# A change to a kernel

A Trainium2 kernel in raw Bass. Each change is traced through the code before it is run; then its result is given, and at the end why.

## The inputs

From the reference program:

~~~python
D_MODEL = 1024
BATCH = 1
SEQ = 512
DEPTH = 1
CHUNK = 64
N_META = 16
Q_BLOCK = 128
HEAD_DIM = 64
N_HEADS_FOX = 8
N_HEADS_SB = 8
WIDTH_FOX = N_HEADS_FOX * HEAD_DIM
WIDTH_SB = N_HEADS_SB * HEAD_DIM
D_FF = 2816
CONV_WIDTH = 3
EPS = 1e-6
SPLIT_SIZES = (WIDTH_FOX, WIDTH_FOX, WIDTH_FOX, N_HEADS_FOX,
               WIDTH_SB, WIDTH_SB, WIDTH_SB, D_MODEL, D_MODEL)
PROJ_WIDTH = sum(SPLIT_SIZES)
SPLIT_POINTS = tuple(sum(SPLIT_SIZES[:i + 1]) for i in range(len(SPLIT_SIZES) - 1))
PLE_DIM = 256
GLA_HEADS = 4
GLA_DK = 128
GLA_DV = 256
GLA_LOWRANK = 16
GLA_TAU = 16.0
GLA_CHUNK = 64
DSA_HEADS = 8
DSA_LATENT = 128
IDX_HEADS = 8
IDX_DIM = 64
TOPK_MAX = 256
REL_BUCKETS = 32
REL_MAX_DIST = 128
IN_SIZES = (
    GLA_HEADS * GLA_DK,
    GLA_HEADS * GLA_DK,
    GLA_HEADS * GLA_DV,
    GLA_HEADS * GLA_DV,
    GLA_LOWRANK,
    DSA_HEADS * DSA_LATENT,
    DSA_LATENT,
    IDX_HEADS * IDX_DIM,
    IDX_DIM,
    IDX_HEADS,
    2 * D_MODEL,
)
def setup_inputs(seed=0):
    out = dict(first_inputs(seed))
    for name, value in second_inputs(seed + 1).items():
        if name != "x":
            out[name + "_2"] = value
    return out
def setup_inputs(seed=0):
    import zlib
    import numpy as np
    out = dict(_drawn_inputs(seed))
    spreads = {}
    factors = {'conv_b': 3.174,
     'ffn1_norm_2': 4.269,
     'mix_norm_2': 2.676,
     'gla_alpha_b_2': 7.122,
     'gla_out_norm_2': 6.235,
     'ckv_norm_2': 8.0,
     'ffn2_norm_2': 5.075,
     'ple_norm_2': 8.0}
    for name, (base, spread) in spreads.items():
        noise = np.random.default_rng([zlib.crc32(name.encode()), seed]).standard_normal(out[name].shape)
        drawn = base * np.exp(spread * noise) if base else spread * noise
        out[name] = __import__('jax').numpy.asarray(drawn.astype(out[name].dtype))
    for name, factor in factors.items():
        out[name] = (out[name] * factor).astype(out[name].dtype)
    return out
~~~

## The kernel

This version passes the check below. Parts that the changes do not touch are left out, as marked.

~~~python
import math
from contextlib import ExitStack
import numpy as np
import concourse.bass as bass
from concourse import mybir
F32 = mybir.dt.float32
F32R = mybir.dt.float32r
I32 = mybir.dt.int32
ALU = mybir.AluOpType
ACT = mybir.ActivationFunctionType
AX = mybir.AxisListType
P = 128
D = 1024
KC = D // P
META = 16
SEQ = 512
T1 = SEQ + META
# ... lines 18 to 21 left out
HALF = 256
XROW = 576
BANK = 512
FF = 2816
FC = FF // P
EPS = 1e-6
NEG = -1e30
UT = 16
# ... lines 30 to 35 left out
U_WOUT = U_O + 4
U_UP = U_WOUT + 4
U_DOWN = U_UP + FC
U_END1 = U_DOWN + FC // 2
U_PLEP = U_END1
U_F1I = U_PLEP + 1
U_F1O = U_F1I + FC
U_GQK = U_F1O + FC // 2
U_GV = U_GQK + 4
# ... lines 45 to 55 left out
U_PLEG = U_F2O + FC // 2
U_END = U_PLEG + 4
(G_PRE, G_MIX, G_FFN, G_POST, G_F1, G_MIX2, G_GLA, G_F2, G_PLE, G_FIN) = range(0, 80, 8)
# ... lines 59 to 63 left out
C_N = C_BF + 1
# ... lines 65 to 90 left out
def chunk_pairs(w):
    v = w.reshape(2, P, KC, P).transpose(1, 2, 0, 3)
    return [np.ascontiguousarray(v).reshape(1, P, UT * P)]
# ... lines 94 to 100 left out
def columns(v):
    return np.asarray(v).reshape(-1, P).T
def layout(v):
    w = v["w_in"][0]
    units = std_units(w, run_of(0, 8)) + row_units(w, 1024)
    units += std_units(w, run_of(1544, 8)) + row_units(w, 2568)
# ... lines 107 to 113 stand in the diff
    units += pairs_up(v["ffn1_w_in_2"][0]) + down_units(v["ffn1_w_out_2"][0])
    w = v["mix_w_in_2"][0]
    units += std_units(w, run_of(0, 8)) + row_units(w, 1024) + row_units(w, 1536)
    blank = np.zeros((D, 24), np.float32)
    narrow = [w[:, 4112:4240], w[:, 4752:4824], blank, w[:, 3072:3088], blank[:, 0:16]]
    units += std_units(np.concatenate(narrow, axis=1), run_of(0, 2))
# ... lines 120 to 128 left out
    stream = np.concatenate(units)
# ... lines 130 to 135 left out
    cvec = np.concatenate([columns(a) for a in gains] + [columns(v["ckv_norm_2"][0]), columns(v["gla_alpha_b_2"][0])]
                          + [columns(v["conv_w"][0][t]) for t in range(3)] + [columns(v["conv_b"][0]), bf], axis=1)
    ident, masks, gmask, onehot = shape_constants()
    corners = [np.tile(m, (8, 1)) for m in (masks[0:META, P:P + META], masks[0:META, 2 * P:2 * P + META].T)]
    fw = np.concatenate([fw] + corners, axis=1)
    return {"wstream": stream, "h0": h0, "fw": fw, "cvec": cvec,
            "alpha_w": v["gla_alpha_w_2"][0], "rel_bias": v["rel_bias_2"],
            "p2": np.ascontiguousarray(v["p_2"][0, 0].T.reshape(2, P, SEQ).transpose(1, 0, 2)),
            "ident_c": ident, "masks_c": masks, "gmask_c": gmask, "onehot_c": onehot}
def build(nc, wstream, h0, fw, cvec, alpha_w, rel_bias, p2, ident_c, masks_c, gmask_c, onehot_c, out):
    n_units = wstream.shape[0]
    with ExitStack() as ctx:
        signals = {}
        def sig(name):
            if name not in signals:
                signals[name] = ctx.enter_context(nc.semaphore(name))
            return signals[name]
        place = {"at": 16512}
        def at(name, shape, dt=F32, offset=None):
            size = int(np.prod(shape[1:])) * 4
            if offset is None:
                offset = place["at"]
                place["at"] += (size + 31) // 32 * 32
            return nc.alloc_sbuf_tensor_at(name, list(shape), dt, offset=offset)
# ... lines 160 to 166 stand in the diff
        arena = place["at"]
        place["at"] += 2 * FC * SEQ * 4
        ident = at("ident", [P, P])
        masks_at = place["at"]
        masks = at("masks", [P, 3 * P + META])
        cv = at("cv", [P, C_N])
        per = at("per", [P, 48])
        small = per[:, 42:45]
        madd_tail = at("madd_tail", [P, META], F32R, offset=place["at"] - 4 * 48)
        madds_tail = at("madds_tail", [P, META], F32R, offset=place["at"] - 4 * 48 + 4 * META)
        ident_r = at("ident_r", [P, P], F32R)
        temp = place["at"]
        room = 229368 - temp
# ... lines 180 to 185 stand in the diff
        one_col = small[:, 0:1]
        neg_col = small[:, 1:2]
        eps_col = small[:, 2:3]
        half_col = per[:, 45:46]
        ps = ctx.enter_context(nc.psum_tensor("ps", [P, 8 * BANK], F32))
        regions = ps[:].rearrange("p (r c) -> p r c", c=2 * BANK)
        LO = BANK - HALF
        def chunks1(b, n=2):
            return regions[:, 2 * b:2 * b + n, LO:LO + TN]
        def bank(i, n=1):
            return ps[:, i * BANK:(i + n) * BANK]
# ... lines 197 to 213 left out
        fw0 = at("fw0", [P, KC * 8 + 2 * META], offset=temp + 4 * T1 + 64)
# ... lines 215 to 344 left out
        SBI = [None]
# ... lines 346 to 349 left out
        STAGE1 = [(0, 1), (2, 3), (4, 5), (0, 1), (2, 3), (4, 5), (6, 7), (0, 1), (2, 3)]
# ... lines 351 to 412 left out
        def stick_places(n, to):
            src = o_bank(n)
            head, i, _ = SBI[n][0]
# ... lines 416 to 422 left out
        def o_region(m, side):
            return ((0, 1), (3, 2))[m % 2][side]
        def gr_bank(c):
            return bank((3, 2, 7, 6)[c] if c < 4 else 7)
# ... lines 427 to 435 stand in the diff
            return bank(2 * (i % 2), 2)
        def glao_at(q):
            return (2, 3, 0, 2)[q]
        GR_IN_STEP = (1, 3, 3, 3, 3, 3, 2, 2, 2, 1, 1, 0, 0, 1, 1, 2, 2, 1, 1, 0, 0, 0, 1, 1, 1, 2, 2, 1, 0, 0, 0,
# ... lines 440 to 443 left out
        def gr_chunks_after(q):
            last = gr_tiles_by(q - 1) if q else UT - 1
            return [c for c in range(1, 8) if last < KC * (c + 1) <= gr_tiles_by(q)]
# ... lines 447 to 457 left out
        def norm_places(n):
            T, at_ = NORMS[n]
# ... lines 460 to 463 left out
        up0, f1, f2 = U_UP % 2, U_F1I % 2, U_F2I % 2
        NORMS = [(T1, 2), (TN, 2 * up0), (TN, 2 * (1 - up0)), (SEQ, 2 * (1 - f1)), (SEQ, 2 * (1 - f1) + 1),
# ... lines 466 to 476 left out
            return sum(6 if e in LAST_BY_PE else 7 for e in range(1, n))
        def hview(k):
            return h[:, k, META:T1]
# ... lines 480 to 489 stand in the diff
                    sp.dma_start(raw[b][:], wstream[bass.ds(i * 2 + b, 1)].rearrange("u p n -> (u p) n")
                                 ).then_inc(sig(f"raw_ready{b}"), 16)
            if n_units % 2:
                sp.wait_ge(sig("lo_done"), n_units - 2)
                sp.dma_start(raw[0][:], wstream[n_units - 1]).then_inc(sig("raw_ready0"), 16)
            for j, half in [(j + e, half) for j in (0, 2) for half in range(2) for e in range(2)]:
                cols = slice(half * BANK, (half + 1) * BANK)
                sp.wait_ge(sig("out_odd" if j % 2 else "out_even"), 2 * (j // 2) + half + 1)
                sp.dma_start(out[0, j * P:(j + 1) * P, cols], outb[j][:, cols]).then_inc(sig("stored"), 16)
            sp.wait_ge(sig("stored"), 128)
        @block.gpsimd
        def _(pool):
            def low_part(b, q, w=BANK):
# ... lines 503 to 519 stand in the diff
                    if u in HI_FIRST and q < 3:
                        pool.wait_ge(sig("hi_first"), 3 * HI_FIRST.index(u) + q + 1)
                    elif q == 0 or u in HI_FIRST:
                        pool.wait_ge(sig("hi_done"), u + 1)
                    for e in range(n):
                        ins = low_part(u % 2, q * n + e, w)
                    if q == 3:
                        ins.then_inc(sig("lo_done"), 1)
                    elif u in QUARTERED:
                        ins.then_inc(sig("lo_first"), 1)
            def low_pairs(first, last):
                with pool.Fori(first, last) as i:
                    for b in range(2):
                        pool.wait_ge(sig("hi_done"), i * 2 + (b + 1))
                        for q in range(3):
                            low_part(b, q)
                        low_part(b, 3).then_inc(sig("lo_done"), 1)
# ... lines 537 to 552 left out
        def _(act):
            step = Count(act, sig("act_step"))
            norms, roots = [1], [1]
            def weights_hi(b, pair, first=False):
# ... lines 557 to 559 left out
                nc.scalar.copy(whi[b][:], raw[b][:]).then_inc(sig("hi_done"), 1)
            def hi_of(u):
                if u < n_units:
                    weights_hi(u % 2, u // 2, u < 2)
            def hi_quarter(u, q):
                b, cols = u % 2, slice(q * BANK, (q + 1) * BANK)
# ... lines 566 to 569 left out
                if q == 3:
                    ins.then_inc(sig("hi_done"), 1)
            def hi_piece(u, q):
                b, cols = u % 2, slice(q * BANK, (q + 1) * BANK)
# ... lines 574 to 576 left out
                nc.scalar.copy(whi[b][:, cols], raw[b][:, cols]).then_inc(sig("hi_first" if q < 3 else "hi_done"), 1)
            def rsqrt_of(total, share):
# ... lines 579 to 581 left out
                nc.scalar.activation(y, total, ACT.Ln, bias=eps_col, scale=share).then_inc(sig("log_done"), 1)
                act.wait_ge(sig("log_done"), n + 1)
                nc.scalar.activation(y, y, ACT.Exp, scale=-0.5).then_inc(sig("root_done"), 1)
            def squares(view, T, wait_source, late):
# ... lines 586 to 598 left out
                total, _ = norm_places(n)
                rsqrt_of(total, 1.0 / D)
            def split_x(turn, x, T, next_weights):
                for k in range(KC):
                    act.wait_ge(sig("nt_ready"), turn * KC + k + 1)
                    nc.scalar.copy(x[:, k, 0:T], nt[k % 3][:, 0:T]).then_inc(sig("xhi_ready"), 1)
                    if k == 1:
                        hi_of(next_weights)
            def raw_x(gain, source, before, chunks=range(KC), view=hview, xh=x2hi, squared=sqa):
                for k in chunks:
                    act.wait_ge(sig(source), before(k))
                    nc.scalar.activation(xh[:, k, 0:view(k).shape[-1]], view(k), ACT.Copy,
                                         scale=cv[:, gain + k:gain + k + 1]).then_inc(sig("xhi_ready"), 1)
                    nc.scalar.activation(squared[:, k, :], view(k), ACT.Square).then_inc(sig("sq_done"), 1)
            def folded_root(n):
# ... lines 614 to 644 stand in the diff
            act.wait_ge(sig("half"), 1)
            nc.scalar.copy(qkf[:, 0, :], regions[:, STAGE1[0][0] // 2, LO:LO + T1]).then_inc(sig("q_raw"), 1)
            act.wait_ge(sig("total_done"), 1)
            nc.scalar.activation(rt[:], regions[:, 3, LO:LO + T1], ACT.Ln, bias=eps_col, scale=1.0 / D
                                 ).then_inc(sig("log_done"), 1)
            act.wait_ge(sig("log_done"), 1)
            nc.scalar.activation(rt[:], rt[:], ACT.Exp, scale=-0.5).then_inc(sig("root_done"), 1)
            hi_of(2)
# ... lines 653 to 656 left out
            hi_of(3)
            hi_of(4)
# ... lines 659 to 847 left out
            def hi_after_ple(q):
                u, cols = U_F1I + 1, slice(q * BANK, (q + 1) * BANK)
# ... lines 850 to 1156 left out
            for j in (1, 3):
                for half in range(2):
                    cols = slice(half * BANK, (half + 1) * BANK)
# ... lines 1160 to 1163 left out
        def _(dve):
            step = Count(dve, sig("dve_step"))
            norms, roots = [1], [1]
            vec = nc.vector
            def add_square(n, k):
                T, _ = NORMS[n]
# ... lines 1170 to 1174 left out
            def refined(total, share, done=None):
                n = roots[0]
                roots[0] += 1
                T = total.shape[-1]
                y, a = root[n % 2][:, 0:T], sum_place(T)
                m = root_m1[:] if T == TN else root_m[:, 0:T]
                dve.wait_ge(sig("log_done"), n + 1)
# ... lines 1182 to 1195 left out
            def norm():
                total, _ = norm_places(norms[0])
                norms[0] += 1
                return refined(total, 1.0 / D)
            def raw_low(gain, k, base, view=hview, xh=x2hi, xl=x2lo):
                T = view(k).shape[-1]
                dve.wait_ge(sig("xhi_ready"), base + k + 1)
                vec.scalar_tensor_tensor(out=xl[:, k, 0:T], in0=view(k), scalar=cv[:, gain + k:gain + k + 1],
                                         in1=xh[:, k, 0:T].bitcast(F32), op0=ALU.mult, op1=ALU.subtract
                                         ).then_inc(sig("x_ready"), 1)
# ... lines 1206 to 1221 left out
            def make_x(view, gain, T, base, xh, xl, scale, other):
                for k in range(KC + 1):
                    if k == 2:
                        other()
                    if k < KC:
                        if k >= 3:
                            dve.wait_ge(sig("x_ready"), base + k - 2)
# ... lines 1229 to 1231 left out
                    if k >= 1:
                        dve.wait_ge(sig("xhi_ready"), base + k)
                        vec.tensor_tensor(xl[:, k - 1, 0:T], nt[(k - 1) % 3][:, 0:T],
                                          xh[:, k - 1, 0:T].bitcast(F32), ALU.subtract
                                          ).then_inc(sig("x_ready"), 1)
            def add_normed(gain, T, first_token, base, mix, low):
                scale = norm()
                for k in range(KC):
                    if k >= 3:
                        dve.wait_ge(sig("res_ready"), base + k - 2)
                    step.up(vec.scalar_tensor_tensor(out=nt[k % 3][:, 0:T], in0=mix[:, k, 0:T],
                                                     scalar=cv[:, gain + k:gain + k + 1], in1=scale,
                                                     op0=ALU.mult, op1=ALU.mult))
                    if k >= 1:
                        low(k - 1)
                    step.wait()
# ... lines 1248 to 1261 stand in the diff
                dve.wait_ge(sig("sq_done"), k + 1)
# ... lines 1263 to 1268 stand in the diff
            step.up(vec.tensor_tensor(x_tail[:], h[:, :, TAIL], gains, ALU.mult))
            dve.wait_ge(sig("log_done"), 1)
            step.up(vec.tensor_scalar(one_m[:], regions[:, 3, LO:LO + T1], -0.5 / D, -0.5 * EPS, ALU.mult, ALU.add))
            dve.wait_ge(sig("root_done"), 1)
# ... lines 1273 to 1279 left out
            def wide(d):
                return regions[:, STAGE1[d][0] // 2, LO:LO + T1 - first_of(d)]
# ... lines 1282 to 1291 left out
            def fox_lo(m):
# ... lines 1293 to 1298 left out
                else:
                    head, i = FOX[m]
                    c, cols = head // 2, slice(i * P, (i + 1) * P)
# ... lines 1302 to 1310 left out
            dve.wait_ge(sig("half"), 2)
# ... lines 1312 to 1330 left out
            dve.wait_ge(sig("half"), 3)
# ... lines 1332 to 1343 left out
            dve.wait_ge(sig("half"), 4)
# ... lines 1345 to 1415 left out
            for n in range(SB_STEPS):
                for d in outs_of(FOX_STEPS + n - 1) if n else []:
                    dense_out(d)
                if n == 0:
# ... lines 1420 to 1430 left out
                    vec.tensor_tensor(corner_p[:], z, corner_l[:, T1 - 1::-1], ALU.subtract).then_inc(sig("sb_sp"), 1)
# ... lines 1432 to 1501 left out
            def scaled_mix(k, a, z, scale):
                return vec.scalar_tensor_tensor(out=nt[k % 3][:, a:z], in0=mix1[:, k, a:z],
                                                scalar=cv[:, G_MIX + k:G_MIX + k + 1], in1=scale[:, a:z],
                                                op0=ALU.mult, op1=ALU.mult)
            def to_residual(k, a, z):
                hk = h[:, k, SKIP + a:SKIP + z]
                return vec.tensor_tensor(hk, hk, nt[k % 3][:, a:z], ALU.add)
# ... lines 1509 to 1515 stand in the diff
                step.up(scaled_mix(0, a, z, mix_scale))
                step.wait()
                to_residual(0, a, z).then_inc(sig(ready), 1)
            dve.wait_ge(sig("root_done"), roots[0] + 1)
            scale = root[roots[0] % 2]
            roots[0] += 1
            for k in range(1, KC):
# ... lines 1523 to 1525 left out
                raw_low(G_FFN, k - 1, KC, whole, xhi, xlo)
                step.wait()
                to_residual(k, 0, TN).then_inc(sig("res_ready"), 1)
            raw_low(G_FFN, KC - 1, KC, whole, xhi, xlo)
            folded_sums(2)
            for q in range(2):
                dve.wait_ge(sig("unit_done"), U_UP + q + 1)
# ... lines 1533 to 1541 left out
            def take_gate(i):
                dve.wait_ge(sig("unit_done"), i * 2 + (U_UP + 1))
                vec.tensor_tensor(up[:], chunks1(U_UP % 2), two_rows, ALU.mult).then_inc(sig("up_gate"), 1)
# ... lines 1545 to 1560 left out
            def take_value(i, to):
                dve.wait_ge(sig("unit_done"), i * 2 + (U_UP + 2))
                vec.tensor_tensor(to, chunks1(1 - U_UP % 2), two_rows, ALU.mult).then_inc(sig("up_value"), 1)
            def hidden_conv(i, at=None):
# ... lines 1565 to 1588 left out
                vec.tensor_tensor(hlo[:, bass.ds(i * 2, 2), :], cvl[:], hhi[:, bass.ds(i * 2, 2), :].bitcast(F32),
                                  ALU.subtract).then_inc(sig("hid_lo"), 1)
# ... lines 1591 to 1958 left out
            for j in (0, 2):
                for half in range(2):
                    cols = slice(half * BANK, (half + 1) * BANK)
# ... lines 1962 to 1965 left out
        def _(pe):
            mm = nc.tensor.matmul
            norms = [1]
            def tile_products(slot, tile, places, xh, xl, first, last):
                cols = slice(tile * P, (tile + 1) * P)
                for p_, (w, xx) in enumerate(((whi, xh), (whi, xl), (wlo, xh))):
                    for dst, tok in places:
                        ins = mm(dst, w[slot][:, cols], xx(tok), start=first and p_ == 0, stop=last and p_ == 2,
                                 skip_group_check=True)
# ... lines 1975 to 1980 left out
            def low_ready(u, q):
                if q < 3:
                    pe.wait_ge(sig("lo_first"), 3 * QUARTERED.index(u) + q + 1)
                else:
                    pe.wait_ge(sig("lo_done"), u + 1)
# ... lines 1986 to 2000 left out
            def norm():
                n = norms[0]
                norms[0] += 1
                T, _ = NORMS[n]
# ... lines 2005 to 2010 left out
                if n in LAST_BY_PE:
                    pe.wait_ge(sig("sq_done"), 8 * n + KC)
                    for tok in parts:
                        ins = mm(total[:, tok], one_col.to_broadcast([P, P]), sq[1][:, tok], start=False, stop=True,
                                 skip_group_check=True)
                ins.then_inc(sig("total_done"), 1)
            def wide_places(banks, first_token=0):
                r, cut = regions[:, banks[0] // 2, :], first_token + HALF
                return [(r[:, LO:BANK], slice(first_token, cut)), (r[:, BANK:BANK + T1 - cut], slice(cut, T1))]
            def chunk_tile(u, c, k, banks, first_token=0):
                return tile_products(u % 2, 2 * k + c, wide_places(banks, first_token), lambda tok: xhi[:, k, tok],
                                     lambda tok: xlo[:, k, tok], k == 0, k == KC - 1)
            def v_tile(u0, j, k, banks):
                w = (u0 + k // 4) % 2
                cols, tok = slice((k % 4) * BANK, (k % 4 + 1) * BANK), v_tokens(j)
                for p_, (xx, ww) in enumerate(((xhi, whi), (xlo, whi), (xhi, wlo))):
                    ins = mm(bank(banks[0]), xx[:, k, tok], ww[w][:, cols], start=(k == 0 and p_ == 0),
                             stop=(k == KC - 1 and p_ == 2), skip_group_check=True)
                return ins
            def chunk(u, c, d):
                if freed(STAGE1[d], d):
                    pe.wait_ge(sig("evac"), freed(STAGE1[d], d))
                for k in range(KC):
                    ins = chunk_tile(u, c, k, STAGE1[d])
                ins.then_inc(sig("unit_done" if c else "half"), 1)
            def v_tail(u0, half, banks):
                for p_, ww in enumerate((whi, wlo)):
                    for g in range(4):
                        ins = mm(bank(banks[0])[group(g)], x_tail[:, 4 * half + g, :],
# ... lines 2040 to 2060 stand in the diff
            ins.then_inc(sig("total_done"), 1)
            pe.wait_ge(sig("fw_lo"), 1)
            pe.wait_ge(sig("q_raw"), 1)
            for k in range(KC):
                cols = slice(8 * k, 8 * k + 8)
                for p_, (ww, xx) in enumerate(((fwh, xhi), (fwh, xlo), (fwl, xhi))):
                    for dst, tok in wide_places(STAGE1[3]):
                        ins = mm(dst[0:8], ww[:, cols], xx[:, k, tok], start=(k == 0 and p_ == 0),
                                 stop=(k == KC - 1 and p_ == 2), skip_group_check=True)
            ins.then_inc(sig("f_done"), 1)
            chunk(1, 1, 4)
            pe.wait_ge(sig("rt_ready"), 2)
            for j in range(4):
                mm(bank(6)[:, j:j + 1], rt[0:1, v_tokens(j)], one_col[0:1], start=(j == 0), stop=False,
                   skip_group_check=True)
            mm(bank(6)[:, 4:5], one_a[0:1, 0:P], one_col[0:1], start=False, stop=True, skip_group_check=True
               ).then_inc(sig("rcol_done"), 1)
            for u in (2, 3):
                pe.wait_ge(sig("lo_done"), u + 1)
# ... lines 2080 to 2083 left out
            def v_step(u0, order, x_, d0):
                j, k = order[x_]
                d = d0 + j
                if x_ == 0:
                    pe.wait_ge(sig("lo_done"), u0 + 1)
                if (j, k) == (0, 4):
                    pe.wait_ge(sig("lo_done"), u0 + 2)
                if k == (0 if j < 4 else 3):
                    pe.wait_ge(sig("evac"), freed(STAGE1[d], d))
# ... lines 2093 to 2099 left out
            def dense(first, last):
                for t in range(first, last):
# ... lines 2102 to 2107 left out
                    if k == 0:
                        if c % 2 == 0:
                            pe.wait_ge(sig("lo_done"), u + 1)
                        pe.wait_ge(sig("evac"), freed(STAGE1[d], d))
                    ins = chunk_tile(u, c % 2, k, STAGE1[d], first_of(d))
                    if k == KC - 1:
                        ins.then_inc(sig("unit_done" if c % 2 else "half"), 1)
# ... lines 2115 to 2130 left out
            def corner_back(src):
                nc.tensor.transpose(o_bank(0)[:, 0:P], src, ident[:]).then_inc(sig("o_done"), 1)
# ... lines 2133 to 2135 left out
            for n in range(FOX_STEPS):
                if n == 0:
# ... lines 2138 to 2141 left out
                    mm(fox_scores(0, 0)[:, SEQ:T1], nident_r[:], madd_tail[:], start=False, stop=True,
                       skip_group_check=True).then_inc(sig("fox_s"), 1)
                elif n < NF:
# ... lines 2145 to 2150 left out
                    for x in range(2):
                        mm(fox_scores(n, x)[:, i * P:], nident_r[:], madd, start=False, stop=True,
                           skip_group_check=True).then_inc(sig("fox_s"), 1)
# ... lines 2154 to 2197 left out
            for n in range(SB_STEPS):
                if n < NS:
# ... lines 2200 to 2204 left out
                    if SBI[n] is None:
                        z = ps[:, 4 * BANK:4 * BANK + T1]
                        for a, e in ((0, SEQ), (SEQ, T1)):
                            for c in range(4):
                                mm(z[group(c), a:e], qz[:, c, :], qkb[:, 4 + c, a:e], start=True, stop=(e == SEQ),
                                   skip_group_check=True)
                        mm(z[:, SEQ:T1], ident_r[:], madds_tail[:], start=False, stop=True, skip_group_check=True
                           ).then_inc(sig("sb_z"), 1)
                    else:
                        for q, (head, i, _) in enumerate(SBI[n]):
                            col = 0 if q == 0 else BANK - P * (i + 1)
                            c = head // 2
                            for b in range(i + 1):
                                for x in range(2):
                                    mm(zs[x][:, col + b * P:col + (b + 1) * P],
                                       qkb[rows_of(x), 4 + c, b * P:(b + 1) * P],
                                       qkb[rows_of(x), c, i * P:(i + 1) * P], start=(q == 0 and b == 0), stop=False,
                                       skip_group_check=True)
# ... lines 2223 to 2235 left out
                elif m > 0:
                    w, subs, tw = sb_width(m), SBI[m], P
                    for x in range(2):
# ... lines 2239 to 2242 left out
                        for q, (head, i, _) in enumerate(subs):
                            col = 0 if q == 0 else BANK - P * (i + 1)
                            if has_sums(m) and i >= 2:
# ... lines 2246 to 2248 left out
                                for sp_ in parts:
                                    ins = mm(acc_[:, col + (i - 1) * P:col + i * P], neg_r.to_broadcast([P, P]),
                                             sp_[:, col + i * P:col + (i + 1) * P], start=False, stop=False,
                                             skip_group_check=True)
# ... lines 2253 to 2261 left out
                if n == SB_STEPS - 1:
                    pe.wait_ge(sig("lo_done"), U_O + 1)
                    pe.wait_ge(sig("evac"), D_END)
                    both_halves(0, 0)
                if m >= 0:
# ... lines 2267 to 2271 left out
                    else:
                        for q, (head, i, _) in enumerate(SBI[m]):
                            col = 0 if q == 0 else BANK - P * (i + 1)
                            for b in range(i + 1):
                                for x in range(2):
                                    vc = slice(64 * (head + x), 64 * (head + x) + 64)
                                    ins = mm(dst[rows_of(x), P * q:P * q + P], vb[:, b, vc],
                                             sb_a[x][:, col + b * P:col + (b + 1) * P], start=(b == 0), stop=(b == i),
                                             skip_group_check=True)
# ... lines 2281 to 2283 left out
            for m in range(8):
                if m >= 2:
                    if m % 2 == 0:
                        pe.wait_ge(sig("lo_done"), U_O + m // 2 + 1)
# ... lines 2288 to 2290 left out
            for j in range(4):
                u = U_WOUT + j
                pe.wait_ge(sig("lo_done"), u + 1)
# ... lines 2294 to 2309 left out
            for src, first in ((sq_sum1, True), (sq[1], False)):
                if not first:
                    pe.wait_ge(sig("sq_done"), 2 * KC)
                for j, t in enumerate(MIX_BLOCKS):
                    ins = mm(mix_sums[:, j:j + 1], src[:, t:t + P], one_col, start=first and j == 0,
                             stop=not first and j == 4, skip_group_check=True)
            ins.then_inc(sig("total_done"), 1)
            norms[0] += 1
            pe.wait_ge(sig("mix_ready"), 5)
            pe.wait_ge(sig("norm_root"), 1)
            for j in range(5):
# ... lines 2321 to 2326 stand in the diff
                pe.wait_ge(sig("lo_done"), i * 2 + (U_UP + q + 1))
                if waits:
                    pe.wait_ge(sig("up_value" if q else "up_gate"), i - 1)
                unit(b, TN, xhi, xlo)
            def raw_pair(unit0, x_base, order, T, xh, xl, to):
                b, seen = unit0 % 2, set()
                for q, k in order:
                    if unit0 + q in QUARTERED:
                        if k % 2 == 0:
                            low_ready(unit0 + q, k // 2)
                    elif ("unit", q) not in seen:
                        pe.wait_ge(sig("lo_done"), unit0 + q + 1)
                    if k not in seen:
                        pe.wait_ge(sig("x_ready"), x_base + k + 1)
# ... lines 2341 to 2346 left out
            def down(unit0, layer):
# ... lines 2348 to 2368 left out
                pe.wait_ge(sig("lo_done"), unit0 + 1)
                two(b0, 0, True, False).then_inc(sig("unit_done"), 1)
                with pe.Fori(0, (FC // 2 - 2) // 2) as i:
                    for b in range(2):
                        pe.wait_ge(sig("lo_done"), i * 2 + (unit0 + 2 + b))
                        two((b0 + 1 + b) % 2, i * 2 + (1 + b), False, False).then_inc(sig("unit_done"), 1)
                rest = FC // 2 - 1 - 2 * ((FC // 2 - 2) // 2)
                for q in range(rest):
# ... lines 2377 to 2379 left out
                    pe.wait_ge(sig("lo_done"), unit0 + j + 1)
# ... lines 2381 to 2385 left out
            def first_high(q, half):
                for c in range(2):
                    dst, tok = places_of(q, c, TN)[half]
                    mm(dst, whi[(U_UP + q) % 2][:, c * P:(c + 1) * P], xhi[:, 0, tok], start=True, stop=False,
                       skip_group_check=True)
            def first_low(q):
                for c in range(2):
                    for w, xx in ((whi, xlo), (wlo, xhi)):
                        for dst, tok in places_of(q, c, TN):
                            mm(dst, w[(U_UP + q) % 2][:, c * P:(c + 1) * P], xx[:, 0, tok], start=False, stop=False,
                               skip_group_check=True)
            pe.wait_ge(sig("lo_done"), U_UP + 1)
            pe.wait_ge(sig("norm_root"), 3)
            first_high(0, 0)
            pe.wait_ge(sig("xhi_ready"), KC + 1)
            first_high(0, 1)
            pe.wait_ge(sig("hi_first"), 3 * HI_FIRST.index(U_UP + 1) + 1)
# ... lines 2403 to 2497 left out
            for u in range(U_GV, U_SPC):
                half, first = (u - U_GV) // 2, (u - U_GV) % 2 == 0
# ... lines 2500 to 2503 left out
                for j in range(4):
                    for k in range(4):
                        tok, cols = slice(j * P, (j + 1) * P), slice(k * BANK, (k + 1) * BANK)
                        for p_, (xx, ww) in enumerate(((x2hi, whi), (x2lo, whi), (x2hi, wlo))):
                            ins = mm(gv_bank(half, j), xx[:, k if first else k + 4, tok], ww[u % 2][:, cols],
                                     start=(first and k == 0 and p_ == 0), stop=(not first and k == 3 and p_ == 2),
                                     skip_group_check=True)
# ... lines 2511 to 2785 left out
    masks = np.concatenate([
        -1.0 * (r >= c), NEG * (c > r), NEG * (r >= c),
        np.where((late >= 0) & (late < q), 0.0, NEG)], axis=1)
# ... lines 2789 to 2797 left out
    return np.eye(P, dtype=np.float32), masks.astype(np.float32), packed, onehot
# ... lines 2799 to 2817 left out
~~~

## The check

Each version is built for the chip and then run in the instruction-level simulator with its race detector on. The run must end, and the outputs must be finite and agree with the reference within bounds. A version can fail by a data race, a semaphore race, a deadlock, NaN or inf, wrong values, a read of memory that it has not written, or a refusal by the build. The simulator fills memory that was never written with NaN and refuses most reads of bytes that still belong to an earlier tile.

## Change 1, to the kernel above

~~~diff
--- before.py
+++ after.py
@@ -107,7 +107,8 @@
     units += std_units(w, run_of(3080, 16))
     fw = w[:, 1536:1544].reshape(KC, P, 8).transpose(1, 0, 2).reshape(P, KC * 8)
     tokens = np.concatenate([v["meta_tokens"], v["x"][0]])
-    h0 = np.ascontiguousarray(tokens.T.reshape(KC, P, T1).transpose(1, 0, 2))
+    h0 = tokens.T.reshape(KC, P, T1).transpose(1, 0, 2).reshape(P, KC * T1)
+    h0 = np.concatenate([columns(v["norm_gains"][0][0]), h0], axis=1)
     units += std_units(np.concatenate([v["w_o_fox"][0], v["w_o_sb"][0]]), run_of(0, 8))
     units += std_units(v["w_out"][0], run_of(0, 8))
     units += pairs_up(v["w_up"][0]) + down_units(v["w_down"][0]) + chunk_pairs(v["ple_w_proj_2"][0])
@@ -160,7 +161,8 @@
         raw = [at(f"raw{b}", [P, UT * P]) for b in range(2)]
         whi = [at(f"whi{b}", [P, UT * P], F32R) for b in range(2)]
         wlo = [at(f"wlo{b}", [P, UT * P], F32R) for b in range(2)]
-        h = at("h", [P, KC, T1])
+        hg = at("hg", [P, KC + KC * T1])
+        h = hg[:, KC:].rearrange("p (k t) -> p k t", t=T1)
         x_at = place["at"]
         xhi, xlo = (at(name, [P, KC, XROW], F32R)[:, :, 0:T1] for name in ("xhi", "xlo"))
         x_spare = x_at + 8 * KC * SEQ
@@ -180,6 +182,7 @@
         masks_r = at("masks_r", [P, 2 * P + META], F32R, offset=masks_at + 4 * P)
         madd = masks_r[:, 0:P]
         madds = masks_r[:, P:2 * P]
+        idle = at("idle", [P, HALF], offset=arena)
         ntri_r = at("ntri_r", [P, P], F32R, offset=temp + 14720)
         neg_r = at("neg_r", [P, 8], F32R, offset=temp + 14720 + 4 * P)[:, 0:1]
         assert 14720 + 4 * P + 32 <= room
@@ -427,9 +430,9 @@
         def gv_bank(half, j):
             return bank(4 * (1 - half) + j)
         PIECE = {u: P for u in (U_UP, U_UP + 1, U_PLEP, U_F1I, U_F1I + 1, U_GR + 2, U_GR + 3, U_MG1, U_DSAO + 1)}
-        QUARTERED = [0, U_UP + 1, U_UP + 2, U_PLEP, U_F1I, U_F1I + 1, U_F1I + 2, U_PLEG + 3]
+        QUARTERED = [0, 1, U_UP + 1, U_UP + 2, U_PLEP, U_F1I, U_F1I + 1, U_F1I + 2, U_PLEG + 3]
         PIECE[U_F1I + 2] = PIECE[U_UP + 2] = BANK
-        HI_FIRST = [0, U_UP + 1, U_UP + 2, U_F1I + 1]
+        HI_FIRST = [0, 1, U_UP + 1, U_UP + 2, U_F1I + 1]
         PIECE[U_PLEG + 3] = P
         PIECE.update({u: 2 * P for u in (U_GQK + 2, U_MG1 + 3, U_GLAO, U_PLEG + 2)})
         def mg1_banks(i):
@@ -480,10 +483,13 @@
         block = ctx.enter_context(nc.Block())
         @block.sync
         def _(sp):
-            sp.dma_start(cv[:], cvec).then_inc(sig("gains_in"), 16)
-            for q in range(4):
-                sp.dma_start(h[:, 2 * q:2 * q + 2, :], h0[:, 2 * q:2 * q + 2, :]).then_inc(sig(f"h_in{q}"), 16)
+            sp.dma_start(hg[:, 0:KC + T1], h0[:, 0:KC + T1]).then_inc(sig("h_in"), 16)
+            sp.dma_start(hg[:, KC + T1:KC + 3 * T1], h0[:, KC + T1:KC + 3 * T1]).then_inc(sig("part_in2"), 16)
+            sp.dma_start(hg[:, KC + 3 * T1:], h0[:, KC + 3 * T1:]).then_inc(sig("part_in3"), 16)
             sp.dma_start(raw[1][:], wstream[1]).then_inc(sig("raw_ready1"), 16)
+            sp.dma_start(fw0[:], fw).then_inc(sig("consts_in"), 16)
+            sp.dma_start(ident[:], ident_c).then_inc(sig("consts_in"), 16)
+            sp.dma_start(masks[:], masks_c).then_inc(sig("consts_in"), 16)
             with sp.Fori(1, n_units // 2) as i:
                 for b in range(2):
                     sp.wait_ge(sig("lo_done"), i * 2 + (b - 1))
@@ -503,17 +509,14 @@
                 cols = slice(q * w, (q + 1) * w)
                 return nc.gpsimd.tensor_tensor(wlo[b][:, cols], raw[b][:, cols], whi[b][:, cols].bitcast(F32),
                                                ALU.subtract)
+            pool.wait_ge(sig("lo_done"), 1)
             for q in range(4):
                 if q < 3:
-                    pool.wait_ge(sig("hi_first"), q + 1)
-                    low_part(0, q).then_inc(sig("lo_first"), 1)
-                else:
-                    pool.wait_ge(sig("hi_done"), 1)
-                    low_part(0, q).then_inc(sig("lo_done"), 1)
-            pool.wait_ge(sig("hi_done"), 2)
-            for q in range(3):
-                low_part(1, q)
-            low_part(1, 3).then_inc(sig("lo_done"), 1)
+                    pool.wait_ge(sig("hi_first"), 3 + q + 1)
+                    low_part(1, q).then_inc(sig("lo_first"), 1)
+                else:
+                    pool.wait_ge(sig("hi_done"), 2)
+                    low_part(1, q).then_inc(sig("lo_done"), 1)
             def low_parts(u, w):
                 n = BANK // w
                 for q in range(4):
@@ -614,31 +617,31 @@
                 norms[0] += 1
                 act.wait_ge(sig("total_done"), n + 1)
                 rsqrt_of(norm_places(n)[0], 1.0 / D)
+            act.dma_start(raw[0][:, 0:BANK], wstream[0][:, 0:BANK]).then_inc(sig("part_in0"), 16)
+            act.dma_start(raw[0][:, BANK:], wstream[0][:, BANK:]).then_inc(sig("part_in1"), 16)
+            act.dma_start(cv[:], cvec).then_inc(sig("gains_in"), 16)
+            nc.scalar.preload_act_table_set("natural_log_exp_and_others")
             for q in range(4):
-                act.dma_start(raw[0][:, q * BANK:(q + 1) * BANK], wstream[0][:, q * BANK:(q + 1) * BANK]
-                              ).then_inc(sig(f"part_in{q}"), 16)
-            act.dma_start(fw0[:], fw).then_inc(sig("fw_in"), 16)
-            act.dma_start(ident[:], ident_c).then_inc(sig("ident_in"), 16)
-            act.dma_start(masks[:], masks_c).then_inc(sig("masks_in"), 16)
-            act.wait_ge(sig("gains_in"), 16)
-            for q in range(4):
-                act.wait_ge(sig(f"part_in{q}"), 16)
+                if q < 2:
+                    act.wait_ge(sig(f"part_in{q}"), 16)
                 cols = slice(q * BANK, (q + 1) * BANK)
                 nc.scalar.copy(whi[0][:, cols], raw[0][:, cols]).then_inc(sig("hi_first" if q < 3 else "hi_done"), 1)
-                act.wait_ge(sig(f"h_in{q}"), 16)
                 for k in (2 * q, 2 * q + 1):
-                    nc.scalar.activation(xhi[:, k, :], h[:, k, :], ACT.Copy, scale=cv[:, G_PRE + k:G_PRE + k + 1]
+                    if k in (0, 1, 3):
+                        act.wait_ge(sig({0: "h_in", 1: "part_in2", 3: "part_in3"}[k]), 16)
+                    nc.scalar.activation(xhi[:, k, :], h[:, k, :], ACT.Copy, scale=hg[:, k:k + 1]
                                          ).then_inc(sig("xhi_ready"), 1)
-            hi_of(1)
-            nc.scalar.preload_act_table_set("natural_log_exp_and_others")
+            act.wait_ge(sig("raw_ready1"), 16)
+            for q in range(4):
+                cols = slice(q * BANK, (q + 1) * BANK)
+                nc.scalar.copy(whi[1][:, cols], raw[1][:, cols]).then_inc(sig("hi_first" if q < 3 else "hi_done"), 1)
             for k in range(KC):
                 nc.scalar.activation(sq0[:, k, :], h[:, k, :], ACT.Square).then_inc(sig("sq_done"), 1)
-            act.wait_ge(sig("fw_in"), 16)
+            act.wait_ge(sig("consts_in"), 48)
+            act.wait_ge(sig("gains_in"), 16)
             nc.scalar.copy(fwh[:], fw0[:, 0:KC * 8]).then_inc(sig("fw_hi"), 1)
             nc.scalar.copy(madd_tail[:], fw0[:, KC * 8:KC * 8 + META]).then_inc(sig("exact_r"), 1)
             nc.scalar.copy(madds_tail[:], fw0[:, KC * 8 + META:]).then_inc(sig("exact_r"), 1)
-            act.wait_ge(sig("ident_in"), 16)
-            act.wait_ge(sig("masks_in"), 16)
             nc.scalar.copy(ident_r[:], ident[:]).then_inc(sig("exact_r"), 1)
             nc.scalar.activation(nident_r[:], ident[:], ACT.Copy, scale=-1.0).then_inc(sig("exact_r"), 1)
             nc.scalar.copy(masks_r[:], masks[:, P:]).then_inc(sig("exact_r"), 1)
@@ -1248,14 +1251,19 @@
                     hk = h[:, k, first_token:first_token + T]
                     vec.tensor_tensor(hk, hk, nt[k % 3][:, 0:T], ALU.add).then_inc(sig("res_ready"), 1)
                 low(KC - 1)
+            vec.memset(idle[:], 0.0).then_inc(sig("cols_ready"), 1)
             step.up(vec.memset(small[:, 0:1], 1.0))
             step.up(vec.memset(small[:, 1:2], -1.0))
             step.up(vec.memset(half_col, -0.5))
             vec.memset(small[:, 2:3], EPS).then_inc(sig("cols_ready"), 1)
-            dve.wait_ge(sig("gains_in"), 16)
             for k in range(KC):
+                if k % 2 == 0:
+                    q, cols = k // 2, slice(k * HALF, k * HALF + BANK)
+                    dve.wait_ge(sig("hi_first" if q < 3 else "hi_done"), q + 1 if q < 3 else 1)
+                    vec.tensor_tensor(wlo[0][:, cols], raw[0][:, cols], whi[0][:, cols].bitcast(F32), ALU.subtract
+                                      ).then_inc(sig("lo_first" if q < 3 else "lo_done"), 1)
                 dve.wait_ge(sig("xhi_ready"), k + 1)
-                vec.scalar_tensor_tensor(out=xlo[:, k, :], in0=h[:, k, :], scalar=cv[:, G_PRE + k:G_PRE + k + 1],
+                vec.scalar_tensor_tensor(out=xlo[:, k, :], in0=h[:, k, :], scalar=hg[:, k:k + 1],
                                          in1=xhi[:, k, :].bitcast(F32), op0=ALU.mult, op1=ALU.subtract
                                          ).then_inc(sig("x_ready"), 1)
             for k in range(1, KC):
@@ -1263,6 +1271,7 @@
                 if k >= 2:
                     dve.wait_ge(sig("sq_first"), k - 1)
                 vec.tensor_tensor(sq0[:, 0, :], sq0[:, 0, :], sq0[:, k, :], ALU.add).then_inc(sig("sq_first"), 1)
+            dve.wait_ge(sig("gains_in"), 16)
             dve.wait_ge(sig("fw_hi"), 1)
             vec.tensor_tensor(fwl[:], fw0[:, 0:KC * 8], fwh[:].bitcast(F32), ALU.subtract).then_inc(sig("fw_lo"), 1)
             gains = cv[:, G_PRE:G_PRE + KC].rearrange("p (k a) -> p k a", a=1).to_broadcast([P, KC, 32])
@@ -1509,7 +1518,7 @@
             dve.wait_ge(sig("total_done"), 2)
             vec.tensor_scalar(mix_mean, mix_sums, 1.0 / D, EPS, ALU.mult, ALU.add).then_inc(sig("norm_mean"), 1)
             norms[0] += 1
-            dve.wait_ge(sig("log_done"), roots[0] + 1)
+            dve.wait_ge(sig("norm_half"), 1)
             for a, z, ready in ((0, HALF, "norm_mean"), (HALF, TN, "res_ready")):
                 if a:
                     dve.wait_ge(sig("norm_root"), 2)
@@ -2040,21 +2049,45 @@
                                  ww[(u0 + half) % 2][:, g * BANK:(g + 1) * BANK].bitcast(F32),
                                  start=(half == 0 and p_ == 0), stop=(half == 1 and p_ == 1), skip_group_check=True)
                 return ins
+            def idle_turns(n):
+                for _ in range(n):
+                    mm(bank(7)[:, 0:HALF], idle[:, 0:P], idle[:], start=True, stop=True)
+            def high_tile(k, c):
+                for dst, tok in wide_places(STAGE1[c]):
+                    ins = mm(dst, whi[0][:, (2 * k + c) * P:(2 * k + c + 1) * P], xhi[:, k, tok], start=k == 0,
+                             stop=False, skip_group_check=True)
+                return ins
+            def low_tile(k, c):
+                cols = slice((2 * k + c) * P, (2 * k + c + 1) * P)
+                for w, xx, last in ((whi, xlo, False), (wlo, xhi, k == KC - 1)):
+                    for dst, tok in wide_places(STAGE1[c]):
+                        ins = mm(dst, w[0][:, cols], xx[:, k, tok], start=False, stop=last, skip_group_check=True)
+                return ins
+            pe.wait_ge(sig("cols_ready"), 1)
+            idle_turns(10)
+            pe.wait_ge(sig("hi_first"), 1)
+            idle_turns(1)
+            for k in range(KC + 1):
+                if k < KC:
+                    if k % 2 == 0:
+                        pe.wait_ge(sig("hi_first" if k < 6 else "hi_done"), k // 2 + 1 if k < 6 else 1)
+                    pe.wait_ge(sig("xhi_ready"), k + 1)
+                    for c in range(2):
+                        high_tile(k, c)
+                if k >= 1:
+                    if k % 2 == 1:
+                        low_ready(0, k // 2)
+                    pe.wait_ge(sig("x_ready"), k)
+                    for c in range(2):
+                        ins = low_tile(k - 1, c)
+                        if k == KC:
+                            ins.then_inc(sig("unit_done" if c else "half"), 1)
             for k in range(KC):
                 if k % 2 == 0:
-                    if k < 6:
-                        pe.wait_ge(sig("lo_first"), k // 2 + 1)
-                    else:
-                        pe.wait_ge(sig("lo_done"), 1)
-                pe.wait_ge(sig("x_ready"), k + 1)
-                ins = chunk_tile(0, 0, k, STAGE1[0])
-                if k == KC - 1:
-                    ins.then_inc(sig("half"), 1)
-                ins = chunk_tile(0, 1, k, STAGE1[1])
-            ins.then_inc(sig("unit_done"), 1)
-            pe.wait_ge(sig("lo_done"), 2)
-            chunk(1, 0, 2)
-            pe.wait_ge(sig("cols_ready"), 1)
+                    low_ready(1, k // 2)
+                ins = chunk_tile(1, 0, k, STAGE1[2])
+            ins.then_inc(sig("half"), 1)
+            pe.wait_ge(sig("cols_ready"), 2)
             pe.wait_ge(sig("sq_first"), 7)
             for dst, tok in wide_places((6, 7)):
                 ins = mm(dst, one_col.to_broadcast([P, P]), sq0[:, 0, tok], start=True, stop=True)
@@ -2321,6 +2354,8 @@
                 n = P if j < 4 else TN - 4 * P
                 ins = mm(mix_scale[:, j * P:j * P + n], mix_root[:, j:j + 1].to_broadcast([P, P]), ident[:, P - n:],
                          start=True, stop=True, skip_group_check=True)
+                if j == 1:
+                    ins.then_inc(sig("norm_half"), 1)
             ins.then_inc(sig("log_done"), 1)
             def up_unit(i, q, waits):
                 b = q
~~~

### Trace

1. Inventory of the hunks.
 - Layout: `h0` becomes `[P, 8 + 8*528]`, gains first. Tensor `hg` replaces `h`, which becomes a view; later offsets grow 32 bytes.
 - `idle`, `[P, 256]` F32, aliases `arena`.
 - `QUARTERED` and `HI_FIRST` gain unit 1.
 - SP: three `hg` loads (`h_in`, `part_in2`, `part_in3`), `raw[1]`, three constant loads on `consts_in`.
 - Pool: unit 0's low part is removed; unit 1's is done in quarters.
 - ACT: two `raw[0]` loads, `cv`, early table preload, copies of `whi[0]`, `xhi`, `whi[1]`.
 - DVE: `idle` memset, `wlo[0]` quarters, `gains_in` wait moved, `norm_half` replaces `log_done`.
 - PE: idle matmuls in bank 7, high/low split for unit 0 in banks 0-3, unit 1 c=0 in banks 4-5, `norm_half` increment at `j == 1`.

2. Layout and space. `hg[:, KC:]` has 4224 columns, which `"p (k t) -> p k t"` splits as 8 by 528. The view begins at byte 32, a multiple of 4. The DMA cuts are [0,536), [536,1592), [1592,4232): gains with k=0, then k=1 and 2, then k=3 to 7. Is there room for 32 bytes? Printed sizes: 16512 + 49152 + 16928 + 36864 + 90112 + 512 + 1600 + 1056 + 192 + 512 = 213440 for `temp`, if the unprinted lines place nothing else. `room` is then 15928, against 15264 in the printed assert. The order of `norm_gains` and the gains list are left out; row [0][0] fits `G_PRE = 0`.

3. ACT waits. At q=0: `part_in0`, `whi[0]` quarter 0, then k=0 waits `h_in` and k=1 waits `part_in2`. At q=1: `part_in1` covers columns 512-2047; k=2 is already loaded, k=3 waits `part_in3`. q=2 and 3 need nothing new. Scale `hg[:, k:k+1]` arrives with `h_in`. Every operand read has its own completed load at full count 16. `raw_ready1` is 16 before `whi[1]`. The `fw0`, `ident` and `masks` reads follow `consts_in` at 48, the full total of three loads, so mixed partial counts cannot satisfy it.

4. Removed names: `fw_in`, `ident_in`, `masks_in`, `h_in0..3`. Does a wait on them remain? None is printed; left-out lines cannot be judged. DVE's `fw0` read waits `fw_hi`, which ACT increments after `consts_in`. DVE's `cv` read for `gains` follows the moved `gains_in`; the `xlo` loop before it reads `hg`, not `cv`.

5. DVE first loop. k=0: waits `hi_first` 1, writes `wlo[0]` columns 0-511, `lo_first` 1; waits `xhi_ready` 1, writes `xlo[0]`. k=4: columns 1024-1535, `hi_first` 3. k=6: columns 1536-2047, `hi_done` 1, `lo_done` 1. ACT's increments come in that order and ACT waits for nothing from DVE here, so no cycle. `raw[0]` and `hg` loads reach DVE through ACT's increments. Inputs of `tensor_tensor` all start at partition 0.

6. Two engines now increment `lo_first` and `lo_done`. Could a wait be met by the wrong one? Pool begins with `pool.wait_ge(sig("lo_done"), 1)`, which follows DVE's three `lo_first` increments. Pool then gives `lo_first` 4, 5, 6 and `lo_done` 2. The two sets are ordered. `hi_first` is 1-3 for unit 0, 4-6 for unit 1, both from ACT; Pool waits `3 + q + 1`, then `hi_done` 2. Later uses take `.index(...)`, which shifts by three just as the new increments do.

7. Buffer reuse. SP reloads `raw[0]` at i=1, b=0 after `lo_done` 1: ACT's copies and DVE's subtractions of all four quarters precede it. `raw[1]` is reloaded after 2. `hi_of(2)` has its wait in left-out lines; its calls follow `half` 1, and PE increments `unit_done` only after the last unit 0 matmul, which had waited for DVE's `lo_done`.

8. PE unit 0. k=0: high tile of columns 0-255 into region 0 and region 1, `start=True`. k=1: high 1, then `low_ready(0, 0)`, `x_ready` 1, low 0. k=3: `low_ready(0,1)`, low 2. k=7: `lo_done` 1, low 6. k=8: `x_ready` 8, low 7, `stop=True`; c=0 increments `half`, c=1 `unit_done`. Does the interleaving disturb accumulation? Destinations are bank 0 columns 256-511 and bank 1 columns 0-271, likewise banks 2 and 3: one group per bank, cleared once. Each k receives all three products. MATMULs complete in order, so `half` covers unit 0's writes to banks 0-1, and PE waits `q_raw` 1 before it writes them again, so ACT's read of banks 0-1 after `half` meets no write to them.

9. PE unit 1, c=0: k=0 `lo_first` 4, k=2 5, k=4 6, k=6 `lo_done` 2. All `xhi`/`xlo` waits were passed. `half` becomes 2, as `chunk(1, 0, 2)` gave. Banks 4-5 are used for the first time, so the dropped `freed` wait has nothing to protect.

10. Idle matmuls. `cols_ready` 1 is the `idle` memset, placed first; 2 is the EPS memset. The later PE wait is now 2, so `one_col` stays covered, and ACT's `eps_col` read follows `total_done`. Bank 7 has no reader until the sum over (6,7) restarts it with `start=True` on the same engine. F32 operands, 128 by 256, write half a bank.

11. Aliasing of `idle`: who next writes the arena's first 1024 bytes? `sq0` takes 16896 bytes, does not fit in `temp`, so may lie in the arena, and ACT writes it with no wait on PE. If it began at `arena`, that would race with PE's idle reads. Its offset is not printed. If `qkf` begins there, its first write waits `half` 1, after all idle reads. The printed lines show no overlap with an early writer, so this stays an open risk rather than a finding.

12. `norm_half`. PE increments after j=1, so columns 0-255 are written, and goes on with j=2 to 4 while DVE reads `mix_scale[:, 0:256]`. Same bank? The placement is left out. A region placed at `LO` changes bank exactly at column `HALF` = 256, and 256 is where DVE's loop divides. With that placement j=2 to 4 go to the next bank. The second half waits `norm_root` 2, the ACT signal that guarded it before. Were `mix_scale` to start on a bank boundary, PE and DVE would collide; the split at `HALF` speaks against that. PE passed `norm_root` 1 and `mix_ready` 5 before j=0, so the rest of DVE's operands keep their order.

13. Weighing. No printed line yields a cycle, a wrong count or a missing operand. Riskiest is DVE's early read of `mix_scale`, closed by `LO = BANK - HALF` provided it uses that placement; next is the `idle` alias, where a failure would be a data race. The forecast is a pass.

Verdict before the run: it passes the check (chance of passing: 80 in 100).

### Result

The version passed the check. It also gave the right result on a Trainium2 chip.

## Why change 1 passed

A near version read memory that it had not written, or went out of bounds:

~~~text
RuntimeError: Attempt to read data for sbuf tensor h_56 (id: 13) accessed memory that's potentially conflicting with
  - hg_55 (line 160, 
~~~

From that version to this one:

~~~diff
--- before.py
+++ after.py
@@ -162,7 +162,6 @@
         whi = [at(f"whi{b}", [P, UT * P], F32R) for b in range(2)]
         wlo = [at(f"wlo{b}", [P, UT * P], F32R) for b in range(2)]
-        h_at = place["at"]
         hg = at("hg", [P, KC + KC * T1])
-        h = at("h", [P, KC, T1], offset=h_at + 4 * KC)
+        h = hg[:, KC:].rearrange("p (k t) -> p k t", t=T1)
         x_at = place["at"]
         xhi, xlo = (at(name, [P, KC, XROW], F32R)[:, :, 0:T1] for name in ("xhi", "xlo"))
~~~

The easiest place to break is the merged load buffer. SP fills it under one name: `sp.dma_start(hg[:, 0:KC + T1], h0[:, 0:KC + T1])` and two more. Nearly every reader uses `h`, for example `nc.scalar.activation(xhi[:, k, :], h[:, k, :], ACT.Copy, scale=hg[:, k:k + 1]`.

The line that keeps it right is `h = hg[:, KC:].rearrange("p (k t) -> p k t", t=T1)`. It allocates nothing, so write and read name one tensor. Its 4224 columns are 8 chunks of 528, and the three loads cut at 536, 1592 and 4232, on chunk edges. `h_in`, `part_in2` and `part_in3`, each waited at 16, cover k=0, k=1 to 2 and k=3 to 7.

The near version made `h` a second allocation over the same bytes, `at("h", [P, KC, T1], offset=h_at + 4 * KC)`. The addresses were the same, yet the simulator refused: "Attempt to read data for sbuf tensor h_56", conflicting with `hg_55`. The deciding rule: the simulator refuses most reads, through one allocation, of bytes that still belong to another that overlaps it. The message does not name the reading instruction; likely it is ACT's first read of `h`. Nothing shows that the near version would go wrong on a chip (not run).

The trace in hindsight. The deciding work is in step 2, which took `h` as a view of `hg` and counted 8 by 528, and step 3, which matched each read to its load. Neither asked under which allocation the bytes are written and read, the point on which the near version failed.

Step 12 guessed the placement of `mix_scale`, and its words "the ACT signal" for `norm_root` rest on unprinted lines. Steps 2, 4, 7 and 11 also leaned on left-out lines. The simulator pass settles that its race detector saw no conflict over `idle` in the arena or between PE's later blocks and DVE's early read, and that the allocation fits. The chip result was right too, though that alone does not prove those orders.

To carry over. When separate loads are merged into one SBUF buffer, check that the old name becomes a view of the new tensor, not a second allocation at the same offset, and that each load's cut and semaphore cover the chunks read behind it.
